# A change to a kernel

A Trainium2 kernel in Tile. Each change is traced through the code before it is run; then its result is given, and at the end why.

## The inputs

From the reference program:

~~~python
D_MODEL = 1024
BATCH = 1
SEQ = 128
DEPTH = 2
DEC_BATCH = 1
DEC_SEQ = 512
PAST_LEN = 128
GRID_W = 64
N_MIXERS = 4
D_GROUP = D_MODEL // N_MIXERS
N_ATT_HEADS = 4
V_DIM = D_GROUP // N_ATT_HEADS
DK = V_DIM // 2
ROPE_BASE = 10000.0
QBLOCK = 128
CONV_B_W = 3
CONV_C_W = 4
RG_BLOCKS = 4
RG_BW = D_GROUP // RG_BLOCKS
RG_C = 8.0
POOL_WINDOWS = (2, 4, 8, 16)
POOL_GW = D_GROUP // len(POOL_WINDOWS)
D_FF = 4 * D_MODEL
N_MOD = 6
N_IN_SPLITS = 9
D_IN = N_IN_SPLITS * D_GROUP
EPS = 1e-6
kernel_name = "hybrid_diffusion_parallel_heads_step"
_drawn_inputs = setup_inputs
def setup_inputs(seed: int = 0) -> dict:
    key = jax.random.key(seed)
    ks = jax.random.split(key, 26)
    f32 = jnp.float32
    nrm = lambda k, shape, s: (jax.random.normal(k, shape, f32) * s)
    a_init = jax.random.uniform(ks[20], (DEPTH, 2, D_GROUP), f32, 0.9, 0.999)
    return {
        'x_prompt': nrm(ks[0], (BATCH, SEQ, D_MODEL), 1.0),
        'x_sample': nrm(ks[1], (DEC_BATCH, DEC_SEQ, D_MODEL), 1.0),
        'cache_k': nrm(ks[2], (DEC_BATCH, DEPTH, N_ATT_HEADS, PAST_LEN, 2 * DK), 1.0),
        'cache_v': nrm(ks[3], (DEC_BATCH, DEPTH, N_ATT_HEADS, PAST_LEN, V_DIM), 1.0),
        'state_rglru': nrm(ks[4], (DEC_BATCH, DEPTH, 2, D_GROUP), 0.5),
        'c': nrm(ks[5], (DEC_BATCH, D_MODEL), 1.0),
        'c_ctx': nrm(ks[6], (D_MODEL,), 1.0),
        'w_ada': nrm(ks[7], (DEPTH, D_MODEL, N_MOD * D_MODEL), 0.5 * D_MODEL ** -0.5),
        'b_ada': nrm(ks[8], (DEPTH, N_MOD * D_MODEL), 0.02),
        'norm_w': 1.0 + nrm(ks[9], (DEPTH, 2, D_MODEL), 0.02),
        'w_in': nrm(ks[10], (DEPTH, D_MODEL, D_IN), D_MODEL ** -0.5),
        'diff_lambda': nrm(ks[11], (DEPTH, 4, DK), 0.1),
        'subln_w': 1.0 + nrm(ks[12], (DEPTH, V_DIM), 0.02),
        'conv_b_w': nrm(ks[13], (DEPTH, CONV_B_W, D_GROUP), CONV_B_W ** -0.5),
        'conv_c_w': nrm(ks[14], (DEPTH, CONV_C_W, D_GROUP), CONV_C_W ** -0.5),
        'conv_c_b': nrm(ks[15], (DEPTH, D_GROUP), 0.02),
        'rg_w': nrm(ks[16], (DEPTH, 2, 2, RG_BLOCKS, RG_BW, RG_BW), RG_BW ** -0.5),
        'rg_b': nrm(ks[17], (DEPTH, 2, 2, D_GROUP), 0.02),
        'rg_lambda': jnp.log(a_init) - jnp.log1p(-a_init),
        'pool_w': nrm(ks[18], (DEPTH, len(POOL_WINDOWS), POOL_GW, POOL_GW), POOL_GW ** -0.5),
        'pool_scale': 1.0 + nrm(ks[19], (DEPTH, D_GROUP), 0.1),
        'w_out': nrm(ks[21], (DEPTH, D_MODEL, D_MODEL), D_MODEL ** -0.5),
        'w_mlp1': nrm(ks[22], (DEPTH, D_MODEL, D_FF), D_MODEL ** -0.5),
        'w_mlp2': nrm(ks[23], (DEPTH, D_FF, D_MODEL), D_FF ** -0.5),
        'final_norm_w': 1.0 + nrm(ks[24], (D_MODEL,), 0.02),
    }
def setup_inputs(seed=0):
    import zlib
    import numpy as np
    out = dict(_drawn_inputs(seed))
    spreads = {}
    factors = {'cache_k': 2.792,
     'state_rglru': 5.479,
     'norm_w': 2.681,
     'subln_w': 64.0,
     'rg_b': 5.845,
     'pool_scale': 3.204,
     'final_norm_w': 7.944,
     'conv_c_b': 2.905}
    for name, (base, spread) in spreads.items():
        noise = np.random.default_rng([zlib.crc32(name.encode()), seed]).standard_normal(out[name].shape)
        drawn = base * np.exp(spread * noise) if base else spread * noise
        out[name] = __import__('jax').numpy.asarray(drawn.astype(out[name].dtype))
    for name, factor in factors.items():
        out[name] = (out[name] * factor).astype(out[name].dtype)
    return out
~~~

## The kernel

This version passes the check below. Parts that the changes do not touch are left out, as marked.

~~~python
import math
from collections import deque
from contextlib import ExitStack
import numpy as np
import concourse.bass as bass
from concourse import mybir
F32 = mybir.dt.float32
F32R = mybir.dt.float32r
AF = mybir.ActivationFunctionType
OP = mybir.AluOpType
AX = mybir.AxisListType
PSUM = bass.MemoryType.PSUM
P = 128
D = 1024
KT = 8
T = 640
NS = 512
NP = 128
CH = 320
DEPTH = 2
EPS = 1e-6
GP = 664
NM = 7
OFF = 50
RP = 645
XC = 642
UP = 643
SWAP8 = [(i + 8) % 16 + 16 * (i // 16) for i in range(32)]
R_BADA = 0
R_NW = 48
R_CB = 64
R_CC = 70
R_CCB = 78
R_RGB = 80
R_LAM = 88
R_PS = 92
R_ST = 94
R_FN = 98
R_SUB = 106
IN_NAMES = ["x_prompt", "x_sample", "cache_k", "cache_v", "state_rglru", "c", "c_ctx", "w_ada", "b_ada",
            "norm_w", "w_in", "diff_lambda", "subln_w", "conv_b_w", "conv_c_w", "conv_c_b", "rg_w", "rg_b",
            "rg_lambda", "pool_w", "pool_scale", "w_out", "w_mlp1", "w_mlp2", "final_norm_w"]
OUTS = [("y_prompt", (1, 128, 1024)), ("y_sample", (1, 512, 1024)), ("new_cache_k", (1, 2, 4, 128, 64)),
# ... lines 44 to 71 left out
class Slots:
    def __init__(self, pool, tags, shape, dtype=F32):
        self.pool, self.free, self.shape, self.dtype = pool, deque(tags), shape, dtype
        self.own, self.n = {}, 0
    def ok(self, n=1):
        return len(self.free) >= n
    def get(self, dtype=None):
        tag = self.free.popleft()
        self.n += 1
        t = self.pool.tile(self.shape, dtype or self.dtype, tag=tag, name=f"{tag}_{self.n}")
        self.own[id(t)] = (tag, t)
        return t
    def put(self, *tiles):
        for t in tiles:
            self.free.append(self.own.pop(id(t))[0])
class Net:
    def __init__(self, tc, es, ins, outs, consts):
        self.tc, self.nc, self.I, self.O = tc, tc.nc, ins, outs
        nc = self.nc
        self.gens = []
        self.const = es.enter_context(tc.tile_pool(name="const", bufs=1))
        big = es.enter_context(tc.tile_pool(name="big", bufs=1))
        self.wst = es.enter_context(tc.tile_pool(name="wst", bufs=3))
        self.whl = es.enter_context(tc.tile_pool(name="whl", bufs=4))
        sl = es.enter_context(tc.tile_pool(name="sl", bufs=1))
        self.gp = es.enter_context(tc.tile_pool(name="gp", bufs=2, space=PSUM))
        pp = es.enter_context(tc.tile_pool(name="pp", bufs=1, space=PSUM))
        self.x = big.tile([P, KT, T], F32, name="x")
        self.hh = big.tile([P, KT, T], F32R, name="hh")
        self.hl = big.tile([P, KT, T], F32R, name="hl")
# ... lines 102 to 105 left out
        self.qk = Slots(sl, ["qk"], [P, 2 * (NS + T)], F32R)
        self.psS = Slots(pp, ["S"], [P, 1536])
        self.psA = Slots(pp, ["TA"], [P, 512])
        self.psB = Slots(pp, ["TB"], [P, 512])
# ... lines 110 to 114 left out
    def setup_consts(self, consts):
        nc, c = self.nc, self.const
        self.cst = c.tile([P, 164], F32, name="cst")
        nc.scalar.dma_start(self.cst, consts[:, 0:164])
        self.ident = self.cst[:, 0:128]
# ... lines 120 to 122 left out
        self.sel = c.tile([P, 2], F32, name="sel")
        selv = self.cst[:, 0:128].rearrange("p (j r) -> p r j", j=4)[:, 0:2, :]
        nc.vector.reduce_sum(self.sel, selv, AX.X)
        self.ones = c.tile([P, P], F32, name="ones")
        nc.vector.memset(self.ones, 1.0)
        self.onehot = c.tile([P, 2, 32], F32, name="onehot")
# ... lines 129 to 131 left out
        self.epsT = c.tile([P, 1], F32, name="epsT")
        nc.vector.memset(self.epsT, EPS)
        self.zeroT = c.tile([P, 1], F32, name="zeroT")
        nc.vector.memset(self.zeroT, 0.0)
        self.PT = [c.tile([P, P], F32, name=f"PT{l}") for l in range(DEPTH)]
        self.mod = [c.tile([P, 48, 2], F32, name=f"mod{l}") for l in range(DEPTH)]
        self.A = [[c.tile([P, KT, 2], F32, name=f"A{l}{w}") for w in range(2)] for l in range(DEPTH)]
        self.SC = c.tile([P, KT, 32], F32, name="SC")
        self.rgw = c.tile([P, 8, P], F32, name="rgw")
        self.plw = c.tile([P, 2, P], F32, name="plw")
        self.kcT = c.tile([P, 2, P], F32, name="kcT")
        self.vsb = c.tile([P, 6, 256], F32, name="vsb")
        self.osb = c.tile([P, 20, 64], F32, name="osb")
        self.small = [c.tile([P, 48], F32, name=f"small{l}") for l in range(DEPTH)]
        self.sm = c.tile([P, 20, 2], F32, name="sm")
        self.mx = [c.tile([P, 16], F32, name=f"mx{i}") for i in range(4)]
        self.mxi = 0
        self.fin = c.tile([P, 64], F32, name="fin")
        self.stt = c.tile([P, 2, 2], F32, name="stt")
    def tmp_ok(self):
        return self.z.ok(5) or self.m.ok(3) or (self.mix_tail and (self.z.ok() or self.m.ok()))
    def tmp_get(self):
        if self.z.ok(5) or not (self.m.ok(3) or (self.mix_tail and self.m.ok())):
            return self.z.get()
        return self.m.get()
    def tmp_put(self, *tiles):
        for t in tiles:
            (self.z if id(t) in self.z.own else self.m).put(t)
    def tick(self):
        self.step()
        for g in list(self.gens):
            try:
                next(g)
            except StopIteration:
                self.gens.remove(g)
    def spawn(self, g, first=False):
        if first:
            self.gens.insert(0, g)
        else:
            self.gens.append(g)
    def until(self, cond, what=""):
        n = 0
        while not cond():
            self.tick()
            n += 1
            assert n <= 3000, what
    def load_next(self):
        if self.loaded >= len(self.items):
            return
        kind, src = self.items[self.loaded][:2]
        nc = self.nc
        t = self.wst.tile([P, 1024], F32, tag="st", name=f"st{self.loaded}")
        if kind == "w":
            nc.sync.dma_start(t.rearrange("p (k c) -> p k c", k=4), src.rearrange("(k p) c -> p k c", p=P))
        elif kind == "d":
            nc.sync.dma_start(t.rearrange("p (k c) -> p k c", k=2), src.rearrange("(k p) c -> p k c", p=P))
        else:
            nc.sync.dma_start(t, src)
        self.stage[self.loaded] = t
        self.loaded += 1
    def step(self):
        nc = self.nc
        if self.half is not None:
            key, st, wh, wl, i = self.half
            nc.vector.tensor_tensor(wl.rearrange("p k c -> p (k c)"), st,
                                    wh.bitcast(F32).rearrange("p k c -> p (k c)"), OP.subtract)
            self.ready[key] = (wh, wl)
            self.half = None
            self.load_next()
            return True
        if self.ii >= len(self.items):
            return False
        it = self.items[self.ii]
        if it[0] == "w":
            if self.live >= 4:
                return False
            self.live += 1
            st = self.stage.pop(self.ii)
            wh = self.whl.tile([P, 4, 256], F32R, tag="wh", name=f"wh{self.ii}")
            wl = self.whl.tile([P, 4, 256], F32R, tag="wl", name=f"wl{self.ii}")
            nc.scalar.copy(wh.rearrange("p k c -> p (k c)"), st)
            self.half = (it[2], st, wh, wl, self.ii)
            self.ii += 1
            return True
        if it[0] == "d":
            return self.ada_dve(*it[2:])
        _, _, l, s, k, j2 = it
        if (k, j2) == (0, 0):
            if not self.psU.ok() or (s == 2 and l == 0 and not self.mix_done):
                return False
            self.ada_ps = self.psU.get()
        st = self.stage.pop(self.ii)
        self.ii += 1
        if j2 == 0:
            self.ada_first = st
            return True
        for g in range(4):
            src = (self.ada_first, st)[g // 2]
            nc.tensor.matmul(self.ada_ps[32 * g:32 * g + 32, :], self.SC[:, k, :],
                             src[:, (g % 2) * 512:(g % 2 + 1) * 512], start=(k == 0), stop=(k == KT - 1),
                             tile_position=(0, 32 * g))
        self.load_next()
        self.load_next()
        if (k, j2) == (KT - 1, 1):
            self.spawn(self.ada_fin(l, s, self.ada_ps), first=True)
        return True
# ... lines 238 to 272 left out
    def ada_dve_items(self, l, s):
        w = self.I["w_ada"]
        return [("d", w[l, kp * 256:(kp + 1) * 256, (4 * s + g) * 512:(4 * s + g + 1) * 512], l, s, g, kp)
                for g in range(4) for kp in range(4)]
    def ada_items(self, l, s):
        w = self.I["w_ada"]
        return [("a", w[l, k * P:(k + 1) * P, s * 2048 + j2 * 1024:s * 2048 + (j2 + 1) * 1024], l, s, k, j2)
                for k in range(KT) for j2 in range(2)]
    def w_items(self, w, key, r0, c0):
        return [("w", w[r0 + h * 512:r0 + (h + 1) * 512, c0:c0 + 256], (key, h)) for h in range(2)]
    def weights(self, key):
        self.until(lambda: (key, 0) in self.ready and (key, 1) in self.ready, f"weights {key}")
        return [self.ready[(key, 0)], self.ready[(key, 1)]]
    def release(self, key):
        for h in range(2):
            self.ready.pop((key, h))
            self.live -= 1
    def ada_fin(self, l, s, ps):
# ... lines 291 to 305 left out
        for g in range(4):
            src = t.rearrange("p (b j r) -> p j b r", b=4, j=4)[:, g, :, 0:2]
            nc.vector.tensor_tensor(self.mod[l][:, 16 * s + 4 * g:16 * s + 4 * g + 4, :], src,
                                    bias[:, 4 * g:4 * g + 4].unsqueeze(2).to_broadcast([P, 4, 2]), OP.add)
        self.psA.put(t)
        which = {0: 0, 2: 1}.get(s)
        if which is not None:
            sc = self.mod[l][:, 8 + 24 * which:16 + 24 * which, :]
            nw = self.PT[l][:, R_NW + 8 * which:R_NW + 8 * which + 8]
            nc.vector.scalar_tensor_tensor(self.A[l][which], sc, 1.0, nw.unsqueeze(2).to_broadcast([P, KT, 2]),
                                           OP.add, OP.mult)
        self.ada_done.add((l, s))
    def load_params(self, l, part):
        nc, I = self.nc, self.I
        self.rows = self.e.get()
        r = self.rows[:, 0:P]
        if part == 0:
            q = nc.scalar
            q.dma_start(r[0:48, :], I["b_ada"][l].rearrange("(r c) -> r c", c=P))
            q.dma_start(r[48:64, :], I["norm_w"][l].rearrange("w (r c) -> (w r) c", c=P))
            ps = self.psB.get()
            nc.tensor.transpose(ps[:, 0:64], r[0:64, :], self.ident[0:64, 0:64])
            nc.vector.tensor_copy(self.PT[l][:, 0:64], ps[:, 0:64])
            self.psB.put(ps)
            self.e.put(self.rows)
            return
        q = nc.gpsimd
        nc.vector.memset(r[32:64, :], 0.0)
        def put(row, ap):
            n = ap.shape[0]
            q.dma_start(r[row - 64:row - 64 + n, :], ap)
# ... lines 337 to 343 left out
        put(R_FN, I["final_norm_w"].rearrange("(f c) -> f c", c=P))
        for h in range(2):
            q.dma_start(r[R_SUB - 64:R_SUB - 63, 64 * h:64 * h + 64], I["subln_w"][l:l + 1, :])
        ps = self.psB.get()
        nc.tensor.transpose(ps[:, 0:64], r[0:64, :], self.ident[0:64, 0:64])
        nc.vector.tensor_copy(self.PT[l][:, 64:128], ps[:, 0:64])
        self.psB.put(ps)
        self.e.put(self.rows)
        lam_init = 0.8 - 0.6 * math.exp(-0.3 * l)
        S = self.small[l]
        b = self.e.get()
# ... lines 355 to 378 left out
        nc.vector.scalar_tensor_tensor(p, p, 2.0, u, OP.mult, OP.add)
        nc.vector.tensor_scalar(S[:, 24:28], p, -4.0, None, OP.mult)
        nc.vector.tensor_scalar(S[:, 28:32], p, 2.0, None, OP.mult)
        nc.vector.tensor_scalar(S[:, 32:40], self.PT[l][:, R_RGB:R_RGB + 8], 0.5, None, OP.mult)
    def zero_blockdiag(self):
        self.nc.gpsimd.memset(self.rgw, 0.0)
        self.nc.gpsimd.memset(self.plw, 0.0)
    def load_layer(self, l):
        nc, I = self.nc, self.I
        q = nc.gpsimd
        for b in range(2):
            sl = slice(64 * b, 64 * b + 64)
            for d in range(2):
                for g in range(2):
                    i0 = 4 * d + 2 * g
                    q.dma_start(self.rgw[sl, i0:i0 + 2, 64 * b:64 * b + 64],
                                I["rg_w"][l, d, g, b:4:2].rearrange("f i o -> i f o"))
            q.dma_start(self.plw[sl, :, 64 * b:64 * b + 64], I["pool_w"][l, b:4:2].rearrange("f i o -> i f o"))
        q.dma_start(self.vsb[:, 0, :].rearrange("p (h d) -> p h d", h=4),
                    I["cache_v"][0, l].rearrange("h t d -> t h d"))
        kc = self.e.get()
        q.dma_start(kc[:, 0:256].rearrange("p (h d) -> p h d", h=4), I["cache_k"][0, l].rearrange("h t d -> t h d"))
        ps = self.psB.get()
        for f in range(2):
            nc.tensor.transpose(ps[:, f * P:(f + 1) * P], kc[:, f * P:(f + 1) * P], self.ident)
        nc.vector.tensor_copy(self.kcT.rearrange("p f c -> p (f c)"), ps[:, 0:256])
        self.psB.put(ps)
        self.e.put(kc)
    def norm_sq(self, k, c, acc):
        nc = self.nc
        cs = slice(c * CH, (c + 1) * CH)
        if k == 0:
            nc.scalar.activation(acc[:, cs], self.x[:, k, cs], AF.Square)
        else:
            s = self.e.get()
            nc.scalar.activation(s[:, 0:CH], self.x[:, k, cs], AF.Square)
            nc.vector.tensor_tensor(acc[:, cs], acc[:, cs], s[:, 0:CH], OP.add)
            self.e.put(s)
    def rinv(self, c, acc, rr):
        nc = self.nc
        cs = slice(c * CH, (c + 1) * CH)
        ps = self.psB.get()
        nc.tensor.matmul(ps[:, 0:CH], self.ones, acc[:, cs], start=True, stop=True)
        nc.scalar.activation(rr[:, cs], ps[:, 0:CH], AF.Sqrt, bias=self.epsT, scale=1.0 / D)
        self.psB.put(ps)
        nc.vector.reciprocal(rr[:, cs], rr[:, cs])
    def hn(self, l, which, c, k, rr):
        nc = self.nc
        A, B = self.A[l][which], self.mod[l][:, 24 * which:24 * which + 8, :]
        t = self.m.get()
        for a, b, st in self.segs(c):
            nc.vector.scalar_tensor_tensor(t[:, a:b], self.x[:, k, a:b], A[:, k, st:st + 1], rr[:, a:b],
                                           OP.mult, OP.mult)
            nc.scalar.activation(self.hh[:, k, a:b], t[:, a:b], AF.Identity, bias=B[:, k, st:st + 1])
        def lo():
            for a, b, st in self.segs(c):
                nc.vector.scalar_tensor_tensor(self.hl[:, k, a:b], t[:, a:b], B[:, k, st:st + 1],
                                               self.hh[:, k, a:b].bitcast(F32), OP.add, OP.subtract)
            self.m.put(t)
        return lo
    def norm_gen(self, l, which, c, acc, rr):
        while not self.psB.ok():
            yield
        self.rinv(c, acc, rr)
        yield
        while (l, 2 * which) not in self.ada_done:
            yield
        if c:
            while self.live < 4 or self.half is not None:
                yield
        prev = None
        for k in range(KT):
            if prev and not self.m.ok():
                prev()
                prev = None
            while not self.m.ok():
                yield
            cur = self.hn(l, which, c, k, rr)
            if prev:
                prev()
            prev = cur
            if k % 2:
                yield
        if prev:
            prev()
        self.norm_done.add((l, which, c))
    def group(self, W, mi, mov, korder, ncols, nm):
        nc = self.nc
        pt = self.gp.tile([P, 512], F32, tag="g", name="g_" + nm)
# ... lines 468 to 478 left out
    def gemm(self, seq, mov, evac, korder=range(KT), pre=None):
        last = {}
        for i, (key, mi, c) in enumerate(seq):
            last[key] = i
        for i, (key, mi, c) in enumerate(seq):
            if pre:
                pre(i)
            W = self.weights(key)
            pt = self.group(W, mi, lambda k: mov(k, c), list(korder), CH,
                            "_".join(str(q) for q in key) + f"_{mi}{'AB'[c]}")
            if last[key] == i:
                self.release(key)
            with self.tc.high_priority(offset=OFF):
                evac(key, mi, c, pt)
            self.tick()
    def mov_h(self, k, c):
        cs = slice(c * CH, (c + 1) * CH)
        return self.hh[:, k, cs], self.hl[:, k, cs]
# ... lines 497 to 512 left out
    def segs(self, c):
        return [(0, CH, 0)] if c == 0 else [(CH, NS, 0), (NS, T, 1)]
    def split_hi_lo(self, src, n):
        hi, lo = self.z.get(F32R), self.z.get(F32R)
        self.nc.scalar.copy(hi[:, 0:n], src)
        yield
        self.nc.vector.tensor_tensor(lo[:, 0:n], src, hi[:, 0:n].bitcast(F32), OP.subtract)
        return hi, lo
    def rope_gen(self, l):
# ... lines 522 to 529 left out
        for f in range(2):
# ... lines 531 to 559 left out
            for h in (2 * f, 2 * f + 1):
# ... lines 561 to 563 left out
                for s in range(2):
                    p0 = 64 * (h % 2) + 32 * s
                    sl = slice(p0, p0 + 32)
                    Q, K = st[s]
                    for r, (qi, ki) in enumerate(((0, 0), (0, 1), (1, 0), (1, 1))):
                        d = slice(32 * r, 32 * r + 32)
                        nc.gpsimd.dma_start(Q[d, 0:NS], parts["q"][qi][sl, :])
                        nc.gpsimd.dma_start(K[d, 0:T], parts["k"][ki][sl, :])
                self.stacks[h] = st
                yield
            self.qk.put(hl)
    def kout_gen(self, l):
        nc = self.nc
        while not (self.psB.ok() and self.e.ok()):
            yield
        ps, o = self.psB.get(), self.e.get()
        for f in range(2):
            nc.tensor.transpose(ps[:, f * P:(f + 1) * P], self.raw["k", f][:, NS:T], self.ident)
        yield
        nc.scalar.copy(o[:, 0:256], ps[:, 0:256])
# ... lines 584 to 592 left out
        ps = self.psS.get()
# ... lines 594 to 648 left out
    def attn_unit(self, l, h, qt):
# ... lines 650 to 654 left out
        ps = self.psS.get()
        st = self.stacks[h]
        for s, parts in ((0, ((128, 0, 384), (512, 384, 640))), (1, ((768, 0, 256), (1024, 256, 640)))):
            Q, K = st[s]
# ... lines 659 to 704 left out
    def attn_gen(self, l):
# ... lines 706 to 708 left out
        while todo or act:
# ... lines 710 to 714 left out
            wait -= 1
            if todo and wait <= 0 and len(act) < 3:
                u = todo[0]
                g = None
# ... lines 719 to 729 left out
        F = self.fin
        ss, r = F[:, 0:20], F[:, 20:40]
# ... lines 732 to 912 left out
    def convb_gen(self, l, f, gc, U):
        nc = self.nc
        w = lambda j: self.PT[l][:, R_CB + 2 * j + f:R_CB + 2 * j + f + 1]
        n = UP - 2
        nc.scalar.activation(gc[:, 0:n], U[:, 0:n], AF.Copy, scale=w(0))
        yield
        for j in range(1, 3):
            nc.vector.scalar_tensor_tensor(gc[:, 0:n], U[:, j:j + n], w(j), gc[:, 0:n], OP.mult, OP.add)
        self.m.put(U)
        self.cb[f] = gc
    def padded(self, n, gaps):
        t = self.m.get()
        for a, b in gaps:
            self.nc.vector.memset(t[:, a:b], 0.0)
        return t
    def layer(self, l, last):
        nc = self.nc
        L = f"L{l}"
        self.raw, self.stacks, self.hsum, self.y, self.cb = {}, {}, {}, {}, {}
        self.xr, self.xp = {}, {}
# ... lines 933 to 937 left out
        def tile_of(name, mi, make):
            if (name, mi) not in store:
                self.until(lambda: self.m.ok(), "m slot " + name)
                store[name, mi] = make()
            return store[name, mi]
        def evac(key, mi, c, pt):
            name = key[1]
            a0 = c * CH
            if name in ("q", "k"):
                t = tile_of(name, mi, lambda: self.m.get())
                nc.scalar.copy(t[:, a0:a0 + CH], pt[:, 0:CH])
                self.raw[name, mi] = t
            elif name in ("xr", "xp"):
                if name == "xr":
                    t = tile_of(name, mi, lambda: self.padded(RP, ((0, 2), (514, 516), (644, 645))))
                    offs, dst = (2, 516 - NS), self.xr
                else:
                    t = tile_of(name, mi, lambda: self.padded(GP, ((0, 8), (520, 528), (656, 664))))
                    offs, dst = (8, 528 - NS), self.xp
                for a, b, st in self.segs(c):
                    o = offs[st]
                    nc.scalar.copy(t[:, a + o:b + o], pt[:, a - a0:b - a0])
                dst[mi] = t
                if (mi, c) == (1, 1):
                    self.spawn(self.rg_gen(l) if name == "xr" else self.pool_gen(l))
            elif name in ("gr", "gc"):
                t = tile_of(name, mi, lambda: self.m.get())
                nc.scalar.copy(t[:, a0:a0 + CH], pt[:, 0:CH])
                if name == "gr" and c == 1:
                    self.spawn(self.gelu_gen(mi, t))
            elif name == "xb":
                t = tile_of(name, mi, lambda: self.padded(UP, ((0, 1), (513, 514), (642, 643))))
                gc = store["gc", mi]
                for a, b, st in self.segs(c):
                    o = (1, 514 - NS)[st]
                    nc.vector.tensor_tensor(t[:, a + o:b + o], pt[:, a - a0:b - a0], gc[:, a:b], OP.mult)
                if c == 1:
                    self.spawn(self.convb_gen(l, mi, gc, t))
            elif name == "gb":
                self.until(lambda: mi in self.cb and (c == 1 or self.z.ok(2)), "gb")
                cb = self.cb[mi]
                if c == 0:
                    self.y[2 + mi] = (self.z.get(F32R), self.z.get(F32R))
                hi, lo = self.y[2 + mi]
                for a, b, st in self.segs(c):
                    o = (0, 513 - NS)[st]
                    nc.vector.tensor_tensor(cb[:, a + o:b + o], pt[:, a - a0:b - a0], cb[:, a + o:b + o], OP.mult)
                for a, b, st in self.segs(c):
                    o = (0, 513 - NS)[st]
                    nc.scalar.copy(hi[:, a:b], cb[:, a + o:b + o])
                for a, b, st in self.segs(c):
                    o = (0, 513 - NS)[st]
                    nc.vector.tensor_tensor(lo[:, a:b], cb[:, a + o:b + o], hi[:, a:b].bitcast(F32), OP.subtract)
                if c == 1:
                    self.m.put(cb)
        def pre(i):
            if i == 4:
                self.until(lambda: (l, 0, 1) in self.norm_done, "normB")
# ... lines 996 to 1001 left out
        W = self.weights((L, "v"))
        for tt in range(5):
            pt = self.gp.tile([P, 512], F32, tag="g", name=f"g_{L}_v{tt}")
            n = 0
            ts = slice(tt * P, (tt + 1) * P)
            for k in range(KT):
# ... lines 1008 to 1011 left out
                if k == 3:
                    self.tick()
            if tt == 4:
                self.release((L, "v"))
            nc.scalar.copy(self.vsb[:, 1 + tt, :], pt[:, 0:256])
            self.tick()
        nc.gpsimd.dma_start(self.O["new_cache_v"][0, l].rearrange("h t d -> t h d"),
                            self.vsb[:, 5, :].rearrange("p (h d) -> p h d", h=4))
        self.v_done = True
        self.prompt_done = False
        self.spawn(self.attn_gen(l), first=True)
        def pre2(i):
            if i == 0:
                self.until(lambda: self.prompt_done and 3 in self.stacks or True)
        raws = [("q", 0), ("q", 1), ("k", 0), ("k", 1)]
        def free_raw():
            while not (self.prompt_done and self.rope_done):
                yield
            for r in raws:
                self.m.put(self.raw[r])
        self.rope_done = False
        def rope_watch():
            while not all(h in self.stacks for h in range(4)):
                yield
            self.rope_done = True
# ... lines 1037 to 1045 left out
        acc, rr = self.m.get(), self.m.get()
        def resid(gate):
            def evac(key, mi, c, pt, final):
                m = key[2] * 2 + mi
                a0 = c * CH
                for a, b, st in self.segs(c):
                    nc.vector.scalar_tensor_tensor(self.x[:, m, a:b], pt[:, a - a0:b - a0],
                                                   self.mod[l][:, gate + m, st:st + 1], self.x[:, m, a:b],
                                                   OP.mult, OP.add)
                if final:
                    self.norm_sq(m, c, acc)
                    if m == KT - 1:
                        final(c)
            return evac
        ev = resid(16)
        def fin1(c):
            self.spawn(self.norm_gen(l, 1, c, acc, rr), first=True)
        def mov_y(k, c):
            cs = slice(c * CH, (c + 1) * CH)
            return self.y[k][0][:, cs], self.y[k][1][:, cs]
        self.gemm(self.order([(L, "o", b) for b in range(4)], lambda i: i == 2), mov_y,
                  lambda key, mi, c, pt: ev(key, mi, c, pt, fin1), korder=[4, 5, 6, 7, 2, 3, 0, 1],
                  pre=lambda i: self.until(lambda: (l, 2) in self.ada_done) if i == 12 else None)
        for k in range(8):
            self.z.put(*self.y[k])
# ... lines 1071 to 1073 left out
        def fin2(c):
            if last:
                self.spawn(self.final_gen(c, acc, rr), first=True)
            else:
                self.spawn(self.norm_gen(l + 1, 0, c, acc, rr), first=True)
        for q in range(4):
            def evac1(key, mi, c, pt):
                m = (key[3] * 2 + mi)
                cs = slice(c * CH, (c + 1) * CH)
                if (m, 0) not in h or h[m, 0][2] != q:
                    h[m, 0] = (self.z.get(F32R), self.z.get(F32R), q)
                hi, lo, _ = h[m, 0]
                self.until(lambda: self.e.ok(2), "e")
                r = self.e.get()
                nc.scalar.activation(r[:, 0:CH], pt[:, 0:CH], AF.Relu)
                nc.scalar.activation(hi[:, cs], r[:, 0:CH], AF.Square)
                def late():
                    nc.vector.tensor_tensor(r[:, 0:CH], r[:, 0:CH], r[:, 0:CH], OP.mult)
                    nc.vector.tensor_tensor(lo[:, cs], r[:, 0:CH], hi[:, cs].bitcast(F32), OP.subtract)
                    self.e.put(r)
                    return
                    yield
                self.spawn(late(), first=True)
            def pre1(i, q=q):
                if q == 0 and i == 4:
                    self.until(lambda: (l, 1, 1) in self.norm_done, "norm2B")
# ... lines 1100 to 1102 left out
            def mov2(k, c):
                cs = slice(c * CH, (c + 1) * CH)
                return h[k, 0][0][:, cs], h[k, 0][1][:, cs]
# ... lines 1106 to 1115 left out
    def final_gen(self, c, acc, rr):
        nc = self.nc
        while not self.psB.ok():
            yield
        self.rinv(c, acc, rr)
        cs = slice(c * CH, (c + 1) * CH)
        yield
        for k in range(KT):
            nc.vector.scalar_tensor_tensor(self.x[:, k, cs], self.x[:, k, cs],
                                           self.PT[0][:, R_FN + k:R_FN + k + 1], rr[:, cs], OP.mult, OP.mult)
            if k % 2:
                yield
        for tt in ((0, 1) if c == 0 else (2, 3, 4)):
            o = self.whl.tile([P, 4, 256], F32, tag="wh", name=f"out{tt}")
            ov = o.rearrange("p k c -> p (k c)")
            for hf in range(2):
                pool = (self.psA, self.psB)[hf]
                while not pool.ok():
                    yield
                ps = pool.get()
                for j in range(4):
                    nc.tensor.transpose(ps[:, j * P:(j + 1) * P], self.x[:, 4 * hf + j, tt * P:(tt + 1) * P],
                                        self.ident)
                if hf == 0:
                    nc.scalar.copy(ov[:, 0:512], ps)
                else:
                    nc.vector.tensor_copy(ov[:, 512:1024], ps)
                pool.put(ps)
            dst = self.O["y_sample"][0, tt * P:(tt + 1) * P, :] if tt < 4 else self.O["y_prompt"][0]
            nc.sync.dma_start(dst, ov)
            yield
        self.norm_done.add(("f", c))
    def boot(self, evac):
        nc, I = self.nc, self.I
        wv = I["w_ada"][0].rearrange("(r p) (h m c) -> p r h m c", p=P, m=4, c=256)
        pieces = {}
        def load(m):
            for h in range(2):
                for r in range(0, KT, 2):
                    t = self.z.get()
                    nc.sync.dma_start(t[:, 0:512].rearrange("p (r c) -> p r c", r=2), wv[:, r:r + 2, h, m, :])
                    pieces[m, h, r] = t
        for m in range(2):
            load(m)
            self.load_next()
            self.load_next()
        cr, xt = self.cr, self.xt
        nc.vector.memset(self.SC, 0.0)
        nc.scalar.activation(cr[0:16, P:2 * P], cr[0:16, 0:P], AF.Silu)
        ps = self.psU.get()
        nc.tensor.transpose(ps[:, 0:16], cr[0:16, P:2 * P], self.ident[0:16, 0:16])
        nc.vector.tensor_copy(self.SC[:, :, 0:2].rearrange("p k s -> p s k"),
                              ps[:, 0:16].rearrange("p (s k) -> p s k", s=2))
        self.psU.put(ps)
        self.e.put(cr)
        self.load_params(0, 0)
        ss = self.fin
        rr = self.m.get()
        for tt in range(5):
            for hf in range(2):
                pool = (self.psA, self.psB, self.psU)[(2 * tt + hf) % 3]
                ps = pool.get()
                for j in range(4):
                    nc.tensor.transpose(ps[:, j * P:(j + 1) * P], xt[tt][:, (4 * hf + j) * P:(4 * hf + j + 1) * P],
                                        self.ident)
                dst = self.x[:, 4 * hf:4 * hf + 4, tt * P:(tt + 1) * P]
                src = ps.rearrange("p (j t) -> p j t", j=4)
                nc.vector.tensor_copy(dst, src)
                pool.put(ps)
            nc.scalar.activation(xt[tt], xt[tt], AF.Square, accum_out=ss[:, tt:tt + 1])
        nc.scalar.activation(ss[:, 0:5], ss[:, 0:5], AF.Sqrt, bias=self.epsT, scale=1.0 / D)
        nc.vector.reciprocal(ss[:, 0:5], ss[:, 0:5])
        dg = self.pt.get()
        ta, tb = self.psA.get(), self.psB.get()
        for tt in range(5):
            nc.vector.tensor_scalar(dg[:, tt * P:(tt + 1) * P], self.ident, ss[:, tt:tt + 1], None, OP.mult)
            dst = ta[:, tt * P:(tt + 1) * P] if tt < 4 else tb[:, 0:P]
            nc.tensor.matmul(dst, self.ones, dg[:, tt * P:(tt + 1) * P], start=True, stop=True)
        nc.scalar.copy(rr[:, 0:512], ta)
        nc.scalar.copy(rr[:, 512:640], tb[:, 0:P])
        self.pt.put(dg)
        self.psA.put(ta)
        self.psB.put(tb)
        S, TA = self.psS.get(), self.psA.get()
        g = [self.gp.tile([P, 512], F32, tag="g", name=f"boot{i}") for i in range(2)]
        acc = [g[0], g[1], S[:, 0:512], S[:, 512:1024], S[:, 1024:1536], TA]
        out = [("q", 0, 0), ("q", 0, 1), ("q", 1, 0), ("q", 1, 1), ("k", 0, 0), ("k", 0, 1)]
        U, tb = self.psU.get(), self.psB.get()
        mod, A, pt = self.mod[0], self.A[0][0], self.PT[0]
        for m in range(4):
            for h in range(2):
                for r in range(KT):
                    c = 32 * (r % 4)
                    nc.tensor.matmul(U[c:c + 32, h * 256:h * 256 + 256], self.SC[:, r, :],
                                     pieces[m, h, r - r % 2][:, (r % 2) * 256:(r % 2) * 256 + 256],
                                     start=(r < 4 and h == 0), stop=(r >= 4 and h == 1), tile_position=(0, c))
                for r in range(0, KT, 2):
                    self.z.put(pieces[m, h, r])
            a = self.pt.get()
            nc.scalar.copy(a[:, 0:512], U)
            for i in range(4):
                nc.tensor.matmul(tb[:, 2 * i:2 * i + 2], a[:, i * P:(i + 1) * P], self.sel, start=True, stop=True)
            self.pt.put(a)
            if m + 2 < 4:
                load(m + 2)
            for h in range(2):
                b0 = R_BADA + 8 * h + 2 * m
                nc.vector.tensor_tensor(mod[:, 8 * h + 2 * m:8 * h + 2 * m + 2, :],
                                        tb[:, 4 * h:4 * h + 4].rearrange("p (k s) -> p k s", s=2),
                                        pt[:, b0:b0 + 2].unsqueeze(2).to_broadcast([P, 2, 2]), OP.add)
            n0 = R_NW + 2 * m
            nc.vector.scalar_tensor_tensor(A[:, 2 * m:2 * m + 2, :], mod[:, 8 + 2 * m:10 + 2 * m, :], 1.0,
                                           pt[:, n0:n0 + 2].unsqueeze(2).to_broadcast([P, 2, 2]), OP.add, OP.mult)
            if m < 2:
                for _ in range(4):
                    self.step()
            for k in (2 * m, 2 * m + 1):
                los = [self.hn(0, 0, c, k, rr) for c in range(2)]
                for lo in los:
                    lo()
                for i, (nm, mi, c) in enumerate(out):
                    wh, wl = self.ready[("L0", nm), k // 4]
                    hi, lo = self.mov_h(k, c)
                    sl = slice(mi * P, mi * P + P)
                    for n, (w, x) in enumerate(((wh, hi), (wl, hi), (wh, lo))):
                        nc.tensor.matmul(acc[i][:, 0:CH], w[:, k % 4, sl], x, start=(k == 0 and n == 0),
                                         stop=(k == KT - 1 and n == 2))
        self.psU.put(U)
        self.psB.put(tb)
        self.m.put(rr)
        self.ada_done.add((0, 0))
        self.norm_done |= {(0, 0, 0), (0, 0, 1)}
        for i, (nm, mi, c) in enumerate(out):
            evac(("L0", nm), mi, c, acc[i])
        self.release(("L0", "q"))
        self.psS.put(S)
        self.psA.put(TA)
        self.zero_blockdiag()
        self.load_params(0, 1)
        self.load_layer(0)
        self.gemm([(("L0", "k"), 1, 0), (("L0", "k"), 1, 1)], self.mov_h, evac)
        for part in range(2):
            self.load_params(1, part)
    def run(self):
        nc, I = self.nc, self.I
        self.ada_done, self.norm_done, self.mix_done = set(), set(), False
        it = []
        for l in range(DEPTH):
            L = f"L{l}"
            win = lambda nm, key: self.w_items(I["w_in"][l], (L, nm), 0, 256 * ["q", "k", "v", "gb", "gc", "xb", "xr", "gr", "xp"].index(nm))
            if l == 0:
                a1, a2 = self.ada_items(0, 1), self.ada_items(0, 2)
                wq, wk = win("q", 0), win("k", 0)
                it += [wq[0], wk[0], wq[1], wk[1]]
                it += a1[0:12] + win("v", 0) + a1[12:16]
            else:
                a2 = None
                it += win("q", 0) + win("k", 0) + win("v", 0)
            for nm in ("xr", "xp", "gc", "xb", "gr", "gb"):
                it += win(nm, 0)
            for b in range(4):
                it += self.w_items(I["w_out"][l], (L, "o", b), 0, 256 * b)
                if l == 0 and b:
                    it += a2[(0, 0, 8, 12)[b]:(0, 8, 12, 16)[b]]
            nxt = [a for s in range(3) for a in self.ada_dve_items(1, s)] if l == 0 else []
            ni = 0
            for q in range(4):
                for b in range(4):
                    it += self.w_items(I["w_mlp1"][l], (L, "1", q, b), 0, 1024 * q + 256 * b)
                    if q or b:
                        it += nxt[ni:ni + 2]
                        ni += 2
                for b in range(4):
                    it += self.w_items(I["w_mlp2"][l], (L, "2", b, q), 1024 * q, 256 * b)
                    if q < 3:
                        it += nxt[ni:ni + 2]
                        ni += 2
            assert ni >= len(nxt)
        self.items = it
        xt = []
        for tt in range(5):
            t = self.whl.tile([P, 4, 256], F32, tag="wh" if tt < 3 else "wl", name=f"xt{tt}")
            tv = t.rearrange("p k c -> p (k c)")
            src = I["x_sample"][0, tt * P:(tt + 1) * P, :] if tt < 4 else I["x_prompt"][0]
            nc.sync.dma_start(tv, src)
            xt.append(tv)
        cr = self.e.get()
        nc.scalar.dma_start(cr[0:8, 0:P], I["c"].rearrange("o (r c) -> (o r) c", c=P))
        nc.scalar.dma_start(cr[8:16, 0:P], I["c_ctx"].rearrange("(r c) -> r c", c=P))
        self.cr, self.xt = cr, xt
        self.layer(0, False)
        self.until(lambda: (1, 0, 1) in self.norm_done)
        self.m.put(*self.acc_rr)
        self.load_layer(1)
        self.layer(1, True)
        self.until(lambda: ("f", 0) in self.norm_done and ("f", 1) in self.norm_done)
def build(tc, ins, outs, consts):
    with ExitStack() as es:
        Net(tc, es, ins, outs, consts).run()
def kernel(**inputs):
# ... lines 1316 to 1320 left out
    for name in IN_NAMES:
        a = np.ascontiguousarray(inputs[name])
        arrays["in_" + name] = a
        ins[name] = nc.dram_tensor("in_" + name, a.shape, mybir.dt.from_np(a.dtype), kind="ExternalInput").ap()
    cst = shape_constants()
    arrays["in_consts"] = cst
    consts = nc.dram_tensor("in_consts", cst.shape, F32, kind="ExternalInput").ap()
    for name, shape in OUTS:
        outs[name] = nc.dram_tensor("out_" + name, shape, F32, kind="ExternalOutput").ap()
# ... lines 1330 to 1334 left out
~~~

## The check

Each version is built for the chip and then run in the instruction-level simulator with its race detector on. The run must end, and the outputs must be finite and agree with the reference within bounds. A version can fail by a data race, a semaphore race, a deadlock, NaN or inf, wrong values, a read of memory that it has not written, or a refusal by the build. The simulator fills memory that was never written with NaN and refuses most reads of bytes that still belong to an earlier tile. Tile gives a tile its slot at its first write; tiles of one tag take their slots in the order in which the code first writes them, while other ready work may be reordered; a deadlock over slots is found when the kernel is built.

## Change 1, to the kernel above

~~~diff
--- before.py
+++ after.py
@@ -22,6 +22,8 @@
 GP = 664
 NM = 7
 OFF = 50
+XEV = ()
+AP1 = {"xr": (0, 8), "xp": (8, 16)}
 RP = 645
 XC = 642
 UP = 643
@@ -315,7 +317,7 @@
             nc.vector.scalar_tensor_tensor(self.A[l][which], sc, 1.0, nw.unsqueeze(2).to_broadcast([P, KT, 2]),
                                            OP.add, OP.mult)
         self.ada_done.add((l, s))
-    def load_params(self, l, part):
+    def load_params(self, l, part, q=None):
         nc, I = self.nc, self.I
         self.rows = self.e.get()
         r = self.rows[:, 0:P]
@@ -329,7 +331,6 @@
             self.psB.put(ps)
             self.e.put(self.rows)
             return
-        q = nc.gpsimd
         nc.vector.memset(r[32:64, :], 0.0)
         def put(row, ap):
             n = ap.shape[0]
@@ -344,11 +345,16 @@
         put(R_FN, I["final_norm_w"].rearrange("(f c) -> f c", c=P))
         for h in range(2):
             q.dma_start(r[R_SUB - 64:R_SUB - 63, 64 * h:64 * h + 64], I["subln_w"][l:l + 1, :])
+        rows = self.rows
+        return lambda: self.derive_params(l, rows, q)
+    def derive_params(self, l, rows, q):
+        nc, I = self.nc, self.I
+        r = rows[:, 0:P]
         ps = self.psB.get()
         nc.tensor.transpose(ps[:, 0:64], r[0:64, :], self.ident[0:64, 0:64])
         nc.vector.tensor_copy(self.PT[l][:, 64:128], ps[:, 0:64])
         self.psB.put(ps)
-        self.e.put(self.rows)
+        self.e.put(rows)
         lam_init = 0.8 - 0.6 * math.exp(-0.3 * l)
         S = self.small[l]
         b = self.e.get()
@@ -383,9 +389,12 @@
     def zero_blockdiag(self):
         self.nc.gpsimd.memset(self.rgw, 0.0)
         self.nc.gpsimd.memset(self.plw, 0.0)
-    def load_layer(self, l):
+    def load_layer(self, l, q):
         nc, I = self.nc, self.I
-        q = nc.gpsimd
+        kc = self.e.get()
+        q.dma_start(kc[:, 0:256].rearrange("p (h d) -> p h d", h=4), I["cache_k"][0, l].rearrange("h t d -> t h d"))
+        q.dma_start(self.vsb[:, 0, :].rearrange("p (h d) -> p h d", h=4),
+                    I["cache_v"][0, l].rearrange("h t d -> t h d"))
         for b in range(2):
             sl = slice(64 * b, 64 * b + 64)
             for d in range(2):
@@ -394,16 +403,14 @@
                     q.dma_start(self.rgw[sl, i0:i0 + 2, 64 * b:64 * b + 64],
                                 I["rg_w"][l, d, g, b:4:2].rearrange("f i o -> i f o"))
             q.dma_start(self.plw[sl, :, 64 * b:64 * b + 64], I["pool_w"][l, b:4:2].rearrange("f i o -> i f o"))
-        q.dma_start(self.vsb[:, 0, :].rearrange("p (h d) -> p h d", h=4),
-                    I["cache_v"][0, l].rearrange("h t d -> t h d"))
-        kc = self.e.get()
-        q.dma_start(kc[:, 0:256].rearrange("p (h d) -> p h d", h=4), I["cache_k"][0, l].rearrange("h t d -> t h d"))
-        ps = self.psB.get()
-        for f in range(2):
-            nc.tensor.transpose(ps[:, f * P:(f + 1) * P], kc[:, f * P:(f + 1) * P], self.ident)
-        nc.vector.tensor_copy(self.kcT.rearrange("p f c -> p (f c)"), ps[:, 0:256])
-        self.psB.put(ps)
-        self.e.put(kc)
+        def derive():
+            ps = self.psB.get()
+            for f in range(2):
+                nc.tensor.transpose(ps[:, f * P:(f + 1) * P], kc[:, f * P:(f + 1) * P], self.ident)
+            nc.vector.tensor_copy(self.kcT.rearrange("p f c -> p (f c)"), ps[:, 0:256])
+            self.psB.put(ps)
+            self.e.put(kc)
+        return derive
     def norm_sq(self, k, c, acc):
         nc = self.nc
         cs = slice(c * CH, (c + 1) * CH)
@@ -567,7 +574,7 @@
                     Q, K = st[s]
                     for r, (qi, ki) in enumerate(((0, 0), (0, 1), (1, 0), (1, 1))):
                         d = slice(32 * r, 32 * r + 32)
-                        nc.gpsimd.dma_start(Q[d, 0:NS], parts["q"][qi][sl, :])
+                        nc.sync.dma_start(Q[d, 0:NS], parts["q"][qi][sl, :])
                         nc.gpsimd.dma_start(K[d, 0:T], parts["k"][ki][sl, :])
                 self.stacks[h] = st
                 yield
@@ -1019,6 +1026,8 @@
                             self.vsb[:, 5, :].rearrange("p (h d) -> p h d", h=4))
         self.v_done = True
         self.prompt_done = False
+        if l == 0:
+            self.derive()
         self.spawn(self.attn_gen(l), first=True)
         def pre2(i):
             if i == 0:
@@ -1076,6 +1085,9 @@
                 self.spawn(self.final_gen(c, acc, rr), first=True)
             else:
                 self.spawn(self.norm_gen(l + 1, 0, c, acc, rr), first=True)
+        if not last:
+            self.load_params(l + 1, 0)
+            self.load_params(l + 1, 1, nc.gpsimd)()
         for q in range(4):
             def evac1(key, mi, c, pt):
                 m = (key[3] * 2 + mi)
@@ -1149,16 +1161,24 @@
         nc, I = self.nc, self.I
         wv = I["w_ada"][0].rearrange("(r p) (h m c) -> p r h m c", p=P, m=4, c=256)
         pieces = {}
+        spare = [t[:, n * 512:n * 512 + 512] for t, w in
+                 ((self.vsb[:, 2:6, :].rearrange("p i c -> p (i c)"), 2), (self.osb.rearrange("p i c -> p (i c)"), 2))
+                 for n in range(w)]
+        qk = self.qk.get(F32)
+        spare += [qk[:, n * 512:n * 512 + 512] for n in range(4)]
         def load(m):
             for h in range(2):
                 for r in range(0, KT, 2):
-                    t = self.z.get()
+                    t = spare.pop() if m == 2 else self.z.get()
                     nc.sync.dma_start(t[:, 0:512].rearrange("p (r c) -> p r c", r=2), wv[:, r:r + 2, h, m, :])
                     pieces[m, h, r] = t
-        for m in range(2):
-            load(m)
-            self.load_next()
-            self.load_next()
+        self.zero_blockdiag()
+        load(0)
+        self.load_next()
+        self.load_next()
+        load(1)
+        load(2)
+        self.load_next()
         cr, xt = self.cr, self.xt
         nc.vector.memset(self.SC, 0.0)
         nc.scalar.activation(cr[0:16, P:2 * P], cr[0:16, 0:P], AF.Silu)
@@ -1172,6 +1192,9 @@
         ss = self.fin
         rr = self.m.get()
         for tt in range(5):
+            nc.scalar.activation(self.hl.rearrange("p k t -> p (k t)")[:, 4096:5120], xt[tt], AF.Square,
+                                 accum_out=ss[:, tt:tt + 1])
+        for tt in range(5):
             for hf in range(2):
                 pool = (self.psA, self.psB, self.psU)[(2 * tt + hf) % 3]
                 ps = pool.get()
@@ -1180,9 +1203,11 @@
                                         self.ident)
                 dst = self.x[:, 4 * hf:4 * hf + 4, tt * P:(tt + 1) * P]
                 src = ps.rearrange("p (j t) -> p j t", j=4)
-                nc.vector.tensor_copy(dst, src)
+                if (2 * tt + hf) in XEV:
+                    nc.scalar.copy(dst, src)
+                else:
+                    nc.vector.tensor_copy(dst, src)
                 pool.put(ps)
-            nc.scalar.activation(xt[tt], xt[tt], AF.Square, accum_out=ss[:, tt:tt + 1])
         nc.scalar.activation(ss[:, 0:5], ss[:, 0:5], AF.Sqrt, bias=self.epsT, scale=1.0 / D)
         nc.vector.reciprocal(ss[:, 0:5], ss[:, 0:5])
         dg = self.pt.get()
@@ -1202,22 +1227,28 @@
         out = [("q", 0, 0), ("q", 0, 1), ("q", 1, 0), ("q", 1, 1), ("k", 0, 0), ("k", 0, 1)]
         U, tb = self.psU.get(), self.psB.get()
         mod, A, pt = self.mod[0], self.A[0][0], self.PT[0]
-        for m in range(4):
-            for h in range(2):
-                for r in range(KT):
+        derive = []
+        def ada(m):
+            for h in (1, 0):
+                for r in reversed(range(KT)):
                     c = 32 * (r % 4)
                     nc.tensor.matmul(U[c:c + 32, h * 256:h * 256 + 256], self.SC[:, r, :],
                                      pieces[m, h, r - r % 2][:, (r % 2) * 256:(r % 2) * 256 + 256],
-                                     start=(r < 4 and h == 0), stop=(r >= 4 and h == 1), tile_position=(0, c))
+                                     start=(r >= 4 and h == 1), stop=(r < 4 and h == 0), tile_position=(0, c))
                 for r in range(0, KT, 2):
-                    self.z.put(pieces[m, h, r])
+                    if m != 2:
+                        self.z.put(pieces[m, h, r])
+            if m == 0:
+                load(3)
+                self.load_next()
+                self.load_next()
+                derive.append(self.load_layer(0, nc.sync))
+                derive.append(self.load_params(0, 1, nc.sync))
             a = self.pt.get()
             nc.scalar.copy(a[:, 0:512], U)
             for i in range(4):
                 nc.tensor.matmul(tb[:, 2 * i:2 * i + 2], a[:, i * P:(i + 1) * P], self.sel, start=True, stop=True)
             self.pt.put(a)
-            if m + 2 < 4:
-                load(m + 2)
             for h in range(2):
                 b0 = R_BADA + 8 * h + 2 * m
                 nc.vector.tensor_tensor(mod[:, 8 * h + 2 * m:8 * h + 2 * m + 2, :],
@@ -1226,13 +1257,17 @@
             n0 = R_NW + 2 * m
             nc.vector.scalar_tensor_tensor(A[:, 2 * m:2 * m + 2, :], mod[:, 8 + 2 * m:10 + 2 * m, :], 1.0,
                                            pt[:, n0:n0 + 2].unsqueeze(2).to_broadcast([P, 2, 2]), OP.add, OP.mult)
+        ada(0)
+        for m in range(4):
+            los = [self.hn(0, 0, c, k, rr) for k in (2 * m, 2 * m + 1) for c in range(2)]
+            for lo in los:
+                lo()
+            if m < 3:
+                ada(m + 1)
             if m < 2:
                 for _ in range(4):
                     self.step()
             for k in (2 * m, 2 * m + 1):
-                los = [self.hn(0, 0, c, k, rr) for c in range(2)]
-                for lo in los:
-                    lo()
                 for i, (nm, mi, c) in enumerate(out):
                     wh, wl = self.ready[("L0", nm), k // 4]
                     hi, lo = self.mov_h(k, c)
@@ -1248,14 +1283,12 @@
         for i, (nm, mi, c) in enumerate(out):
             evac(("L0", nm), mi, c, acc[i])
         self.release(("L0", "q"))
+        self.qk.put(qk)
         self.psS.put(S)
         self.psA.put(TA)
-        self.zero_blockdiag()
-        self.load_params(0, 1)
-        self.load_layer(0)
+        kc, self.derive = derive
         self.gemm([(("L0", "k"), 1, 0), (("L0", "k"), 1, 1)], self.mov_h, evac)
-        for part in range(2):
-            self.load_params(1, part)
+        kc()
     def run(self):
         nc, I = self.nc, self.I
         self.ada_done, self.norm_done, self.mix_done = set(), set(), False
@@ -1267,11 +1300,13 @@
                 a1, a2 = self.ada_items(0, 1), self.ada_items(0, 2)
                 wq, wk = win("q", 0), win("k", 0)
                 it += [wq[0], wk[0], wq[1], wk[1]]
-                it += a1[0:12] + win("v", 0) + a1[12:16]
+                it += win("v", 0)
             else:
                 a2 = None
                 it += win("q", 0) + win("k", 0) + win("v", 0)
             for nm in ("xr", "xp", "gc", "xb", "gr", "gb"):
+                if l == 0 and nm in AP1:
+                    it += a1[AP1[nm][0]:AP1[nm][1]]
                 it += win(nm, 0)
             for b in range(4):
                 it += self.w_items(I["w_out"][l], (L, "o", b), 0, 256 * b)
@@ -1306,7 +1341,7 @@
         self.layer(0, False)
         self.until(lambda: (1, 0, 1) in self.norm_done)
         self.m.put(*self.acc_rr)
-        self.load_layer(1)
+        self.load_layer(1, nc.gpsimd)()
         self.layer(1, True)
         self.until(lambda: ("f", 0) in self.norm_done and ("f", 1) in self.norm_done)
 def build(tc, ins, outs, consts):
~~~

### Trace

1. Hunks in order.
- Globals `XEV = ()` and `AP1`, read in `boot` and `run`.
- `load_params` gains `q`; part 1 now returns a closure over `derive_params`, so the `e` slot `rows` is held longer and the `psB` use comes later.
- `load_layer` gains `q`; it fills `kc`, `vsb[:, 0]`, `rgw`, `plw` and returns a closure that writes `kcT`.
- `rope_gen`: the Q copies move to `nc.sync`.
- `layer`: `self.derive()` after v for layer 0; layer 1's parameters load before the MLP.
- `boot`: eight spare pieces in `vsb`, `osb`, `qk`; `zero_blockdiag` first; five `load_next` calls; Square output into `hl`; `ada(m)` in reversed order and one m ahead; four `hn` at once.
- `run`: the `a1` items move before xr and xp; the `load_layer(1, ...)` call is adapted.

2. Spare pieces. `vsb[:, 2:6, :]` is 4·256 = 1024 columns, giving two pieces. `osb` is 20·64 = 1280, giving two of 512. `qk` is 2·(512+640) = 2304, giving four of 512. That is 8, and `load(2)` takes 2·4 = 8, so `spare.pop()` never runs empty. All are F32, since `qk` comes from `get(F32)`. Does another boot write hit them? `load_layer` writes only `vsb[:, 0, :]`, and v writes `vsb[:, 1 + tt, :]` later in program order, a WAR that Tile tracks. `if m != 2` keeps slices out of `z.put`. `self.qk.put(qk)` comes before any later get.

3. z slots. `load(0)` and `load(1)` hold 16; `ada(0)` returns 8 and `load(3)` takes 8. The old code also peaked at 16. For their slots the new `load(3)` DMAs wait only for `ada(0)` matmuls, whose pieces were loaded earlier.

4. The accumulation in U. First trip: h=1, r=7, c=96, `start=(r >= 4 and h == 1)` true; r=6,5,4 start quadrants 64, 32, 0. Then r=3..0 accumulate on columns 256:512. At h=0, r=7..4 have no start. Do they add to stale data? The Trainium skill's PSUM page says that a first matmul clears the bits of the whole bank on its quadrants, so columns 0:256 are clear and are overwritten; r=3..0 add, and `stop` falls on r<4, h=0. Could an h=0 matmul run before the h=1 start? Tile orders same-bank pairs within a tensor, and two TensorE instructions get queue order. For m=1..3 the start waits for `nc.scalar.copy(a[:, 0:512], U)`, a tracked WAR. Each quadrant has its own chain.

5. Is A ready for `hn`? `ada(0)` writes mod columns 0,1,8,9 and A columns 0,1; the m=0 `hn` calls use k=0,1. `ada(1)` is traced before the m=1 loop head, which uses k=2,3. At m=3, `ada(3)` was traced in trip 2 and nothing follows. `tb` is rewritten only after its two vector reads, in program order.

6. Four `hn` calls at once hold four `m` tiles plus `rr`, five in all, where three were held before. The list of `m` tags is in left-out `__init__` lines. The printed layer holds four raws and asks for further `m` tiles for padded inputs, so five is not more than the code already needs at once.

7. Square output: `hl` flattened is 8·640 = 5120, so 4096:5120 is in bounds and 1024 wide like `xt[tt]`. The accumulator goes to `ss[:, tt:tt + 1]`; the Sqrt comes after all five. `lo` later overwrites all of `hl` for k=6 and 7 before `mov_h` matmuls read it. `xt` keeps its raw values for the transposes. With `XEV` empty every copy stays on VectorE.

8. Weight stage. Does five ahead on three `wst` slots starve or cycle? `st3` waits for item 0's subtract and `st4` for item 1's. Those need `st0`, `st1` and `wh`/`wl` slots: item 1's `wh` needs `xt0` released, whose readers are Square and transposes. None needs `st3`, `load_layer` or `rows`. Even in strict sync order (`load(3)`, `st3`, `st4`, `kc`, ...), no DMA waits for a later one. `step` at m=0 handles items 0,1 (first halves of q, k), and at m=1 items 2,3, which cover k//4 = 1.

9. The moved `a1` items: 0:8 before xr and 8:16 before xp. Each run holds whole (k, j2) pairs, and each pair loads two, so the lead stays five. The first needs `psU.ok()`; `boot` has put U back, and `step` reaches it during v's ticks, before `attn_gen` is spawned. Is the gate `resid(16)` read before `ada_fin(0,1)`? All sixteen precede the xp weights, far ahead of w_out. Parts of `ada_fin` and `attn_gen` are left out and are not guessed at.

10. Held `e` slots: `kc` and `rows` together are two, and `self.e.ok(2)` in the MLP shows at least two exist. `cr` and part 0's rows are already returned. `kc()` runs after `tb` has been put back, so `psB` is free. `derive_params` puts `rows` before taking `b`.

11. Does `self.derive()` find `psB` taken? It calls `psB.get()` without a guard. `kout_gen` holds it over a yield; if spawned before v, its printed head takes `psB` at once, and v's ten ticks follow. The spawn site and the rest of `kout_gen` and `rope_gen` are left out. Consumers of `PT[0][:, 64:128]` and `small[0]` that show, such as `convb_gen`, are spawned after it.

12. Layer 1's parameters: `load_params(1, ...)` runs after the w_out gemm. `norm_gen` takes and returns `psB` inside `rinv` with no yield, and `late` has not yet held `e`. Can an ada item of layer 1 read `PT[1]` first? They come behind the mlp1 weights, `live >= 4` holds `step` back, and a group needs four `d` items per g; the bias use shown sits in `ada_fin`.

13. Engine legality of the Q copies. `nc.sync.dma_start(Q[d, 0:NS], parts["q"][qi][sl, :])`: the Trainium skill's DMA page says that a cast belongs to GpSimd only, and that a float32r destination always casts. Is Q float32r here? `self.qk` is F32R, and it is the source side. Q comes from `st`, made in left-out lines of `rope_gen`, where its dtype or a bitcast would show. If Q is F32R, the build refuses; the printed lines do not settle it. The other moved loads that show (`kc`, `vsb`, `rgw`, `plw`, `rows`) are F32 to F32 and legal on sync.

14. Weighing. Everything in printed lines closes: spare count, PSUM starts, A before `hn`, stage lead, `e` and `psB` lifetimes. The riskiest closed access is the non-start h=0 half of U, closed by the h=1 `start` clearing the whole bank. What remains open is the dtype of Q on `nc.sync`, a possible build refusal, and behind it the unguarded `psB.get()`. The forecast is a pass, with refusal the chief alternative.

Verdict before the run: it passes the check (chance of passing: 62 in 100).

### Result

The version was refused by the build.

~~~text
ValueError: only gpsimd can initiate dmas that cast (dtypes that differ, or float32r to float32r), but attempted to cast in_=AP(tensor=Tile(name='qk_2_800', shape=VecI64([128, 2304]), dtype=dt.float32r, base_partition=0, manual_sbuf_range=None, manual_base_name=None, donated_from=None), offset=0, ap=[[2304, 32], [1, 512]], const_val=None, runtime_checks=(), dep_tracking_offset=None) to out=AP(tensor=Tile(name='z14_27_921', shape=VecI64([128, 642]), dtype=dt.float32r, base_partition=0, manual_sbuf_range=None, manual_base_name=None, donated_from=None), offset=0, ap=[[642, 32], [1, 512]], const_val=None, runtime_checks=(), dep_tracking_offset=None)
  line 1341, in run: self.layer(0, False)
  line 1024, in layer: self.tick()
  line 166, in tick: next(g)
  line 577, in rope_gen: nc.sync.dma_start(Q[d, 0:NS], parts["q"][qi][sl, :])
~~~

## Trying a fix

Step 13 of the trace names this refusal. The source is `qk_2_800` and the destination `z14_27_921`, both float32r, so `nc.sync.dma_start(Q[d, 0:NS], ...)` counts as a cast. The copy can be issued from GpSimd, like the K copy beside it.

~~~diff
--- before.py
+++ after.py
@@ -575,5 +575,5 @@
                     for r, (qi, ki) in enumerate(((0, 0), (0, 1), (1, 0), (1, 1))):
                         d = slice(32 * r, 32 * r + 32)
-                        nc.sync.dma_start(Q[d, 0:NS], parts["q"][qi][sl, :])
+                        nc.gpsimd.dma_start(Q[d, 0:NS], parts["q"][qi][sl, :])
                         nc.gpsimd.dma_start(K[d, 0:T], parts["k"][ki][sl, :])
                 self.stacks[h] = st
~~~

GpSimd may issue a DMA between float32r tiles, and the passing version issued this copy there, so the refusal goes. The other loads moved to sync are F32 to F32, and the rest of the change stays. The build stopped inside v's ticks, so what follows is untried: `self.derive()` calls `psB.get()` unguarded and fails if a generator holds `TB`. That weighs moderately against a likely pass. Chance of passing: 77 in 100.

The patched version passed the check.

The run confirms that the refusal came from the queue of the Q copy and that no second fault lay behind it; the patched version was not run on a chip. The patch cures the fault: GpSimd may issue a copy that casts. It gives up one part of the change, the Q copies on `nc.sync`, and leaves the rest. The unguarded `self.derive()` found `psB` free. No other printed line needs mending.

## Why change 1 failed

Both operands are float32r, and that pair counts as a cast. The Trainium skill's DMA page says that a float32r source is read as float32, so a float32r destination always casts, and casting is SWDGE only; sync is HWDGE. Before the change the same operands went through `nc.gpsimd`, and that queue alone made the Q copies legal.

On a chip. The build refuses this version, so no program exists and nothing reaches a chip.

The trace in hindsight. Step 13 found the right line and the right rule, then left it open: "If Q is F32R, the build refuses; the printed lines do not settle it". Step 14 ranked this as the chief alternative behind a pass.

The allocation of `st` is left out, but printed lines pointed to the answer. The printed hi and lo operands, in `split_hi_lo`, in the `gb` branch and in `evac1`, are all taken with `self.z.get(F32R)`, and Q is filled from two parts (`qi` 0 or 1), so it looked like a split operand of the same kind. The copy shows no bitcast, whereas `split_hi_lo` writes `hi[:, 0:n].bitcast(F32)` where float32 is wanted. Step 14 weighed a pass above a refusal that these lines made likely.

Step 11's possible conflict over `psB.get()` could not show in the failing version, whose build stopped during v's ticks, before `self.derive()`. The patched version leaves that call as it was and passed, so it was no fault there.

To carry over. When a DMA moves from `nc.gpsimd` to `nc.sync`, read the dtype of both operands where each tile is taken, since `get(dtype)` can override the pool's: dtypes that differ, or a destination accessed as float32r whatever the source, count as a cast, which only GpSimd may issue, so such a copy stays on `nc.gpsimd` unless no conversion is needed and a bitcast gives both operands one dtype other than float32r, such as F32.
